# A change to a kernel

A Trainium2 kernel in raw Bass. Each change is traced through the code before it is run; then its result is given, and at the end why.

## The inputs

From the reference program:

~~~python
D_MODEL = 1024
BATCH = 1
SEQ = 128
DEPTH = 1
DEC_BATCH = 1
DEC_SEQ = 128
PAST_LEN = 128
GRID_W = 64
N_HEADS_ATT = 8
N_KV_HEADS = 2
GQA_GROUP = N_HEADS_ATT // N_KV_HEADS
DH_ATT = 64
D_ATT = N_HEADS_ATT * DH_ATT
ROPE_THETA = 10000.0
Q_BLOCK = 128
N_HEADS_M = 4
DH_M = 128
D_M = N_HEADS_M * DH_M
CHUNK = 128
D_MIX = D_ATT + D_M
N_GATE_COLS = 4 * N_HEADS_M
P_IN = D_ATT + 2 * N_KV_HEADS * DH_ATT + 4 * D_M + N_GATE_COLS
N_EXPERTS = 64
TOP_K = 8
N_GROUPS = 8
TOPK_GROUPS = 4
D_EXPERT = 256
ROUTED_SCALE = 2.5
TOKEN_BLOCK = 128
EPS = 1e-6
NEG_INIT = -1e30
kernel_name = "hybrid_mlstm_gqa_moe_diffusion_step"
_drawn_inputs = setup_inputs
def setup_inputs(seed: int = 0) -> dict:
    key = jax.random.key(seed)
    ks = jax.random.split(key, 32)
    nrm = lambda i, shape, s=1.0: jax.random.normal(ks[i], shape, jnp.float32) * s
    d = D_MODEL
    return {
        "x_prompt": nrm(0, (BATCH, SEQ, d)),
        "x_sample": nrm(1, (DEC_BATCH, DEC_SEQ, d)),
        "cache_attn_k": nrm(2, (DEC_BATCH, DEPTH, N_KV_HEADS, PAST_LEN, DH_ATT)),
        "cache_attn_v": nrm(3, (DEC_BATCH, DEPTH, N_KV_HEADS, PAST_LEN, DH_ATT)),
        "state_mlstm_c": nrm(4, (DEC_BATCH, DEPTH, 2, N_HEADS_M, DH_M, DH_M), 0.1),
        "state_mlstm_n": nrm(5, (DEC_BATCH, DEPTH, 2, N_HEADS_M, DH_M), 0.1),
        "state_mlstm_m": nrm(6, (DEC_BATCH, DEPTH, 2, N_HEADS_M), 0.5),
        "c": nrm(7, (DEC_BATCH, d)),
        "c_ctx": nrm(8, (d,)),
        "w_mod": nrm(9, (DEPTH, d, 6 * d), 0.3 * d ** -0.5),
        "b_mod": nrm(10, (DEPTH, 6 * d), 0.02),
        "norm1_w": 1.0 + nrm(11, (DEPTH, d), 0.05),
        "norm2_w": 1.0 + nrm(12, (DEPTH, d), 0.05),
        "w_in": nrm(13, (DEPTH, d, P_IN), d ** -0.5),
        "q_norm_w": 1.0 + nrm(14, (DEPTH, DH_ATT), 0.05),
        "k_norm_w": 1.0 + nrm(15, (DEPTH, DH_ATT), 0.05),
        "b_gates": nrm(16, (DEPTH, 2, 2, N_HEADS_M), 0.1) + jnp.array([0.0, 3.0], jnp.float32)[None, :, None, None],
        "m_norm_w": 1.0 + nrm(17, (DEPTH, D_M), 0.05),
        "w_out": nrm(18, (DEPTH, D_MIX, d), D_MIX ** -0.5),
        "router_w": nrm(19, (DEPTH, d, N_EXPERTS), d ** -0.5),
        "router_bias": nrm(20, (DEPTH, N_EXPERTS), 0.01),
        "w_gate": nrm(21, (DEPTH, N_EXPERTS, d, D_EXPERT), d ** -0.5),
        "w_up": nrm(22, (DEPTH, N_EXPERTS, d, D_EXPERT), d ** -0.5),
        "w_down": nrm(23, (DEPTH, N_EXPERTS, D_EXPERT, d), D_EXPERT ** -0.5),
        "ws_gate": nrm(24, (DEPTH, d, D_EXPERT), d ** -0.5),
        "ws_up": nrm(25, (DEPTH, d, D_EXPERT), d ** -0.5),
        "ws_down": nrm(26, (DEPTH, D_EXPERT, d), D_EXPERT ** -0.5),
    }
def setup_inputs(seed=0):
    import zlib
    import numpy as np
    out = dict(_drawn_inputs(seed))
    spreads = {}
    factors = {'cache_attn_k': 4.052,
     'cache_attn_v': 4.055,
     'state_mlstm_c': 5.06,
     'state_mlstm_n': 8.0,
     'state_mlstm_m': 7.33,
     'q_norm_w': 8.0,
     'm_norm_w': 8.0,
     'router_bias': 2.764}
    for name, (base, spread) in spreads.items():
        noise = np.random.default_rng([zlib.crc32(name.encode()), seed]).standard_normal(out[name].shape)
        drawn = base * np.exp(spread * noise) if base else spread * noise
        out[name] = __import__('jax').numpy.asarray(drawn.astype(out[name].dtype))
    for name, factor in factors.items():
        out[name] = (out[name] * factor).astype(out[name].dtype)
    return out
~~~

## The kernel

This version passes the check below. Parts that the changes do not touch are left out, as marked.

~~~python
from contextlib import ExitStack
import numpy as np
import concourse.bass as bass
from concourse import mybir
F32 = mybir.dt.float32
F32R = mybir.dt.float32r
I32 = mybir.dt.int32
ALU = mybir.AluOpType
ACT = mybir.ActivationFunctionType
AX = mybir.AxisListType
P = 128
NST = 2
D = 1024
KD = D // P
NH, NKV, DH = 8, 2, 64
GQ = NH // NKV
NM, DM = 4, 128
NE, TOPK, NG, TOPG = 64, 8, 8, 4
GE = NE // NG
FE = 256
JF = FE // P
# ... lines 22 to 30 left out
ROWS = 40
CAP = 64
ROUNDS = NST * P // CAP
EW = KD * FE
SLOT = 3 * EW
NSLOT = 4
# ... lines 37 to 39 left out
CH = 4096
def build(nc, t, o, overflow_at=CAP):
    ctx = ExitStack()
    with ctx:
        early = ExitStack()
        late = ExitStack()
        def sb(name, shape, dt=F32, where=ctx):
            return where.enter_context(nc.sbuf_tensor(name, shape, dt))
        def sem(name):
            return ctx.enter_context(nc.semaphore(name))
        def bc(ap, axis, shape):
            return ap.unsqueeze(axis).to_broadcast(shape)
        bank = [ctx.enter_context(nc.psum_tensor(f"bank{b}", [P, 512], F32)) for b in range(8)]
        filled = [sem(f"bank{b}_filled") for b in range(8)]
        drained = [sem(f"bank{b}_drained") for b in range(8)]
        def banks(text):
            return [(name, int(b), 1) for name, b in (item.split(":") for item in text.split())]
        plan = banks("rA0_0:4 rA0_1:5 cA0:6 xT0:0 xT1:1 xT2:2 xT3:3 rA1_0:7 rA1_1:4 cA1:5 "
# ... lines 58 to 61 left out
                     "qm1:7 km1:0 pv1:1 nd0_0:2 nd0_1:3 den0:4 st1:5 bm1_0:6 bm1_1:7 c0:0 c1:1 rg2_0:6 rg2_1:7 in_0:2 in_1:3 "
                     "gg1_0:4 gg1_1:5 gg1_2:6 gg1_3:7 nT:0 nd1_0:1 nd1_1:2 den1:3 hm0:4 y0_0:5 y0_1:6 hm1:7 "
# ... lines 64 to 67 left out
        where, fills, drains, before = {}, {}, {}, {}
# ... lines 69 to 74 left out
        def claim(name):
            if before[name]:
                nc.tensor.wait_ge(drained[where[name]], before[name])
            return bank[where[name]]
        def complete(name, ins):
            ins.then_inc(filled[where[name]], 1)
        def product(eng, name):
            eng.wait_ge(filled[where[name]], fills[name])
            return bank[where[name]]
# ... lines 84 to 91 left out
        ring = sb("ring", [P, NSLOT * SLOT])
# ... lines 93 to 102 left out
        ident = sb("ident", [P, P])
        ones = sb("ones", [P, P])
        ccol = sb("ccol", [P, NST, KD])
        cexp = sb("cexp", [P, NST, KD])
        crec = sb("crec", [P, NST, KD])
        csil = sb("csil", [P, KD, P // CT])
        bcol = sb("bcol", [P, 6, KD])
        ncol = sb("ncol", [P, 2, KD])
        modc = sb("modc", [P, 2, KD, NST])
        acol = sb("acol", [P, KD, NST])
        modc2 = sb("modc2", [P, 2, KD, NST])
        acol2 = sb("acol2", [P, KD, NST])
# ... lines 115 to 120 stand in the diff
        ptT = gb[:, :, :].rearrange("p a (h q) -> p a h q", h=NH)
        xlo = sb("xlo", [P, KD, NST * P], F32R, where=early)
        sq = sb("sq", [P, 640], where=early)
        ssq = sb("ssq", [P, 10], where=early)
# ... lines 125 to 150 stand in the diff
        dk = sb("dk", [P, 4 * NM, P], where=early)
        dec = dk[:, 0:2 * NM, :].rearrange("p (d h) q -> p d h q", d=2)
        kw = dk[:, 2 * NM:4 * NM, :].rearrange("p (d h) e -> p d h e", d=2)
        cst = proj[:, 0, QM:VM].rearrange("p (c e) -> p c e", e=DM)
        dens = sb("dens", [P, 4, 2 * NM], where=early)
        nst = sb("nst", [NH, P], where=early)
        hs = proj[:, :, QA:KA]
        og = proj[:, :, OM:PIN]
        mw = qT[:, :, :].rearrange("p a b -> p (a b)")
        hss = sb("hss", [P, 2, NM], where=early)
        early.close()
        ws = sb("ws", [P, SLOT], where=late)
        before_tok = sb("before_tok", [P, P], where=late)
        iota = sb("iota", [P, CAP], where=late)
        hhi = sb("hhi", [P, NST, KD, P], F32R, where=late)
        hlo = sb("hlo", [P, NST, KD, P], F32R, where=late)
        pone = sb("pone", [P, NST, 4, CAP], F32R, where=late)
        ptone = sb("ptone", [P, 2, NST * P], F32R, where=late)
        gslot = sb("gslot", [P, 2], where=late)
        xe = sb("xe", [P, KD, 4 * CAP], where=late)
        sil = sb("sil", [P, FE], where=late)
        act_e = sb("act_e", [P, FE], where=late)
        actT = sb("actT", [P, JF, 2 * CAP], where=late)
# ... lines 174 to 203 left out
        wsg_loaded, ws_loaded, rt_loaded = sem("wsg_loaded"), sem("ws_loaded"), sem("rt_loaded")
# ... lines 205 to 219 left out
        mw_loaded, state_out = sem("mw_loaded"), sem("state_out")
# ... lines 221 to 227 left out
        g_loaded = [sem(f"g_loaded{s}") for s in range(NSLOT)]
        u_loaded = [sem(f"u_loaded{s}") for s in range(NSLOT)]
        dn_loaded = [sem(f"dn_loaded{s}") for s in range(NSLOT)]
# ... lines 231 to 244 left out
        def chunk(c, *dims):
            return ring[:, (c % 4) * CH:(c % 4 + 1) * CH]
# ... lines 247 to 272 left out
        for i, parts in enumerate(loads):
            got[i % 4] += 16 * len(parts)
            need.append(got[i % 4])
        wout = ring[:, 4 * CH:4 * CH + 2 * CH].rearrange("p (k n) -> p k n", k=KD)
# ... lines 277 to 279 left out
        def proj_upper(c):
            w = CHUNKS[c][1]
            base = (c % 2) * CH
            return w_upper_over[:, base:base + KD * w].rearrange("p (k n) -> p k n", k=KD)
        def proj_rest(c):
            w = CHUNKS[c][1]
            base = (proj_chunk[c] % 4) * CH
            return w_rest_over[:, base:base + KD * w].rearrange("p (k n) -> p k n", k=KD)
# ... lines 288 to 295 left out
        def expert_tiles(s):
            base = s * SLOT
            return (ring[:, base:base + EW].rearrange("p (k f) -> p k f", k=KD),
                    ring[:, base + EW:base + 2 * EW].rearrange("p (k f) -> p k f", k=KD),
                    ring[:, base + 2 * EW:base + 3 * EW].rearrange("p (j n) -> p j n", j=JF))
# ... lines 301 to 305 left out
        def _(sp):
            def chunk_free(i):
                if isinstance(last_use[i], str):
                    product(sp, last_use[i])
                else:
                    sp.wait_ge(chunk_used, last_use[i])
            def load_chunk(i):
                if i >= 4:
                    chunk_free(i - 4)
                for src, off, w in loads[i]:
                    kk, n = src.shape[1], src.shape[2]
                    dst = chunk(i)[:, 0:kk * w].rearrange("p (k n) -> p k n", k=kk)[:, :, off:off + n]
                    sp.dma_start(dst, src).then_inc(chunk_loaded[i % 4], 16)
            sp.dma_start(ccol[:, 0, :], t["c_ctx"].rearrange("(p k) -> p k", k=KD)).then_inc(c_loaded, 16)
            sp.dma_start(ccol[:, 1, :], t["c"][0].rearrange("(p k) -> p k", k=KD)).then_inc(c_loaded, 16)
            for i in range(N_LOADS):
                if i == mod_first["A1"]:
                    sp.dma_start(xt[:, 0, :], t["x_prompt"][0]).then_inc(x_loaded, 16)
                    sp.dma_start(xt[:, 1, :], t["x_sample"][0]).then_inc(x_loaded, 16)
                if i == mod_first["g2"]:
# ... lines 326 to 355 stand in the diff
            with sp.Fori(0, NE // NSLOT - 1) as g:
                refill(g * NSLOT + NSLOT, g * (NSLOT // 2))
            sp.wait_ge(cnt_ready, 1)
            cnt = sp.value_load(cint[0:1, 0:1], min_val=0, max_val=NST * P)
            for r in range(1, ROUNDS):
                with sp.If(cnt > r * overflow_at):
                    with sp.Fori(0, NE // NSLOT) as g:
                        refill(g * NSLOT, g * (NSLOT // 2) + (r * NE - NSLOT) // 2)
            for i, (n, s) in enumerate(((1, 0), (1, 1), (0, 0), (0, 1))):
                w = slice(512 * n, 512 * n + 512)
                sp.wait_ge(final_ready[s], i // 2 + 1)
                sp.dma_start(o["y_sample" if s else "y_prompt"][0][:, w], outb[:, s, w]).then_inc(out_done, 16)
            sp.wait_ge(out_done, 64)
        @block.gpsimd
        def _(pool):
# ... lines 371 to 373 left out
            pool.affine_select(out=ident[:, :], in_=ident[:, :], compare_op=ALU.not_equal, fill=1.0, base=0,
# ... lines 375 to 377 left out
            for s in range(NST):
                for r in [P // CT * c + s for c in range(CT)] + [BROW]:
                    ins = pool.affine_select(out=pick[:, s, :], in_=pick[:, s, :], compare_op=ALU.not_equal, fill=1.0,
                                             base=-r, pattern=[[0, P]], channel_multiplier=1)
# ... lines 382 to 387 left out
            for j in range(2):
                pool.dma_start(kdup[:, 1, :, j, :], t["cache_attn_k"][0, 0].rearrange("h t d -> t h d")).then_inc(qk_loaded, 16)
            pool.dma_start(vcache[:, :, :], t["cache_attn_v"][0, 0].rearrange("h t d -> t h d")).then_inc(qk_loaded, 16)
# ... lines 391 to 393 left out
            for d in range(2):
                pool.dma_start(m0[32 * d + NM:32 * d + 2 * NM, :],
# ... lines 396 to 401 left out
            chain(pool.memset(mask[:, :, :], 0.0))
            pool.affine_select(out=mask[:, 0, :], in_=mask[:, 0, :], compare_op=ALU.is_ge, fill=NEG, base=0,
                               pattern=[[1, P]], channel_multiplier=-1).then_inc(const_masks, 1)
            pool.affine_select(out=mask[:, 1, :], in_=mask[:, 1, :], compare_op=ALU.is_ge, fill=NEG, base=0,
                               pattern=[[-1, P]], channel_multiplier=1).then_inc(const_masks, 1)
            pool.dma_start(n0r[:, :], t["state_mlstm_n"][0, 0].rearrange("a h d -> (a h) d")).then_inc(cm_loaded, 16)
            pool.dma_start(c0[:, :, :], t["state_mlstm_c"][0, 0].rearrange("a h d e -> d (a h) e")).then_inc(cm_loaded, 16)
            pool.wait_ge(kout_ready, 1)
            pool.dma_start(o["new_attn_k"][0, 0].rearrange("h t d -> t h d"),
                           proj[:, 0, KA:VA].rearrange("p (h d) -> p h d", h=NKV)).then_inc(state_out, 16)
            pool.dma_start(o["new_attn_v"][0, 0].rearrange("h t d -> t h d"),
                           proj[:, 0, VA:GT].rearrange("p (h d) -> p h d", h=NKV)).then_inc(state_out, 16)
            pool.wait_ge(rows_in, 1)
            for d in range(2):
                pool.dma_start(o["new_mlstm_m"][0, 0, d].rearrange("(h a) -> h a", a=1),
                               mlast[32 * d:32 * d + NM, 1:2]).then_inc(state_out, 16)
            product(pool, "s1_3")
# ... lines 419 to 422 left out
            pool.dma_start(o["new_mlstm_c"][0, 0].rearrange("a h d e -> d (a h) e"), cst[:, :, :]).then_inc(state_out, 16)
            evacuated(pool, "nT")
            pool.dma_start(o["new_mlstm_n"][0, 0].rearrange("a h d -> (a h) d"), nst[:, :]).then_inc(state_out, 16)
            pool.wait_ge(x1_ready, 4)
            pool.wait_ge(state_out, 16 * 6)
            chain(pool.memset(before_tok[:, :], 1.0))
            pool.affine_select(out=before_tok[:, :], in_=before_tok[:, :], compare_op=ALU.is_gt, fill=0.0, base=0,
                               pattern=[[1, P]], channel_multiplier=-1).then_inc(late_consts, 1)
            pool.iota(iota[:, :], [[1, CAP]], base=0, channel_multiplier=0,
                      allow_small_or_imprecise_dtypes=True).then_inc(late_consts, 1)
            chain(pool.memset(tri[:, :, :], 1.0))
            pool.affine_select(out=tri[:, :, :], in_=tri[:, :, :], compare_op=ALU.is_gt, fill=0.0, base=0,
                               pattern=[[1, NG], [-1, NG]], channel_multiplier=0).then_inc(late_consts, 1)
            for i, n in enumerate((1, 0)):
# ... lines 437 to 440 left out
        def _(pe):
            mm = nc.tensor.matmul
            def chunk_ready(i):
                pe.wait_ge(chunk_loaded[i % 4], need[i])
            def mod_rows(name):
                ps = [claim(f"r{name}_{n}") for n in range(2)]
                for a in range(2):
# ... lines 448 to 450 left out
                    for n in range(2):
                        for c in range(CT):
                            r = P // CT * c
                            ins = mm(ps[n][r:r + P // CT, :], csil[:, 4 * a + c, :], w[:, c, 512 * n:512 * n + 512],
# ... lines 455 to 459 left out
            def mod_columns(name, buf):
# ... lines 461 to 464 left out
                for k in range(KD):
                    ins = mm(ps[:, NST * k:NST * k + NST], rsb[0:BROW, buf, k::KD], pick[0:BROW, :, 0],
                             start=True, stop=True)
                complete(prod, ins)
            def mod_spread(name, buf):
# ... lines 470 to 472 left out
                for s in range(NST):
                    for n in range(2):
                        ps = claim(f"g{name}_{2 * s + n}")
                        ins = mm(ps[:, :], pick[:, s, :], rsb[:, buf, 512 * n:512 * n + 512], start=True, stop=True)
# ... lines 477 to 484 left out
            def project(c):
# ... lines 486 to 493 left out
                for s in range(NST):
                    ps = claim(f"pj{c}_{s}")
                    tok = slice(s * P, s * P + P)
                    for k in range(KD):
                        if c == 0:
                            if k % 4 == 0:
                                evacuated(pe, f"xT{s + k // 2}")
                            ins = mm(ps[:, 0:w], hT[:, k, tok], wv[:, k, :], start=(k == 0), stop=(k == KD - 1))
                            continue
                        mm(ps[:, 0:w], xhi[:, k, tok], proj_upper(c)[:, k, :], start=(k == 0), stop=False)
                        mm(ps[:, 0:w], xhi[:, k, tok], proj_rest(c)[:, k, :], start=False, stop=False)
                        ins = mm(ps[:, 0:w], xlo[:, k, tok], proj_upper(c)[:, k, :], start=False, stop=(k == KD - 1))
# ... lines 506 to 602 left out
            def m_initial():
                for d in range(2):
                    ps = claim(f"in_{d}")
                    for h in range(NM):
                        ins = mm(ps[:, h * DM:h * DM + DM], qmT[:, h, :], c0[:, d * NM + h, :], start=True, stop=True)
                    complete(f"in_{d}", ins)
            def m_out_transposes(s):
                pe.wait_ge(hm_ready, s + 1)
                ps = claim(f"hm{s}")
                for h in range(NM):
                    ins = nc.tensor.transpose(ps[:, h * P:h * P + P], hs[:, s, h * DM:h * DM + DM], ident[:, :])
# ... lines 614 to 627 left out
            for q in range(2):
                ins = nc.tensor.transpose(ps[0:ROWS, q * P:q * P + P], gi[:, q, :], ident[:, :])
# ... lines 630 to 637 left out
            for i, r in enumerate((3, 5, 6, 7)):
                nc.tensor.transpose(ps[:, i * ROWS:(i + 1) * ROWS], rows[:, r, :], ident[0:ROWS, 0:ROWS])
            ins = nc.tensor.transpose(ps[:, 4 * ROWS:4 * ROWS + NH], n0r[:, :], ident[0:NH, 0:NH])
# ... lines 641 to 674 left out
            for s in range(NST):
                evacuated(pe, f"hm{s}")
                for n in range(2):
                    ps = claim(f"y{s}_{n}")
                    tok, w = slice(s * P, s * P + P), slice(512 * n, 512 * n + 512)
                    for k in range(KD):
                        if (s, n, k) == (0, 1, KD - 3):
                            m_out_transposes(1)
                        mm(ps[:, :], mixed_hi[:, k, tok], wout_hi[:, k, w], start=(k == 0), stop=False)
                        mm(ps[:, :], mixed_hi[:, k, tok], wout_lo[:, k, w], start=False, stop=False)
                        ins = mm(ps[:, :], xlo[:, k, tok], wout_hi[:, k, w], start=False, stop=(k == KD - 1))
# ... lines 686 to 690 left out
            for s in range(NST):
                for k in range(KD):
                    if k % 4 == 0:
                        evacuated(pe, f"x2T{s + k // 2}")
                    ins = mm(ps[:, s * NE:(s + 1) * NE], hT[:, k, s * P:s * P + P], rw[:, k, :],
# ... lines 696 to 703 left out
            def shared_product(ps, off):
                w = ws[:, off:off + EW].rearrange("p (k f) -> p k f", k=KD)
                for j in range(JF):
                    for k in range(KD):
                        ins = mm(ps[:, j * 256:(j + 1) * 256], w[:, k, j::JF], hT[:, k, :], start=(k == 0), stop=(k == KD - 1))
                return ins
            pe.wait_ge(wsg_loaded, 16)
# ... lines 711 to 713 left out
            mm(ps[:, 0:NE], before_tok[:, :], chosen[:, 0, :], start=True, stop=True)
            mm(ps[:, NE:2 * NE], ones[:, :], chosen[:, 0, :], start=True, stop=False)
            mm(ps[:, NE:2 * NE], before_tok[:, :], chosen[:, 1, :], start=False, stop=True)
            mm(ps[:, 2 * NE:3 * NE], ones[:, :], chosen[:, 0, :], start=True, stop=False)
            ins = mm(ps[:, 2 * NE:3 * NE], ones[:, :], chosen[:, 1, :], start=False, stop=True)
            complete("pos", ins)
            acc = [[bank[0], bank[1]], [bank[2], bank[3]]]
            for name in ("hb1_0", "hb1_1", "sg"):
                evacuated(pe, name)
            def shared_up(gathers):
                pe.wait_ge(x_copied, gathers)
                pe.wait_ge(ws_loaded, 32)
                shared_product(bank[7], EW).then_inc(su_filled, 1)
                pe.wait_ge(sact_ready, 1)
            def shared_down():
                wd = ws[:, 2 * EW:].rearrange("p (j n) -> p j n", j=JF)
                for s in range(NST):
                    for n in range(2):
                        for j in range(JF):
                            mm(acc[s][n][:, :], sact[:, j, s * P:s * P + P], wd[:, j, 512 * n:512 * n + 512],
                               start=False, stop=False, skip_group_check=True)
            def gather(q, group):
                if q == 0:
                    pe.wait_ge(one_ready, group + 1)
                    pe.wait_ge(posm_ready, 1)
                if q == 3:
                    pe.wait_ge(x_copied, group * 4 + 1)
                ps = bank[(7, 4, 5, 7)[q]]
                for k in range(2):
                    for i, (s, h) in enumerate(((0, hhi), (0, hlo), (1, hhi), (1, hlo))):
                        ins = mm(ps[:, k * 256:k * 256 + 256], h[:, s, 2 * q + k, :],
                                 pone[:, s, :, :].rearrange("p a b -> p (a b)"), start=(i == 0), stop=(i == 3))
                ins.then_inc(x_filled, 1)
            def slots_to_tokens(par, e):
                ps = bank[6 - par]
                one = [pone[:, s, 2 * par:2 * par + 2, :].rearrange("p a b -> p (a b)").bitcast(F32) for s in range(NST)]
                for s in range(NST):
                    nc.tensor.transpose(ps[:, s * P:s * P + P], one[s], ident[:, :])
# ... lines 752 to 774 stand in the diff
                    pe.wait_ge(y_hi, n_pair * 2 + (i + 1))
                    pe.wait_ge(y_lo, n_pair * 2 + (i + 1))
                    for s in range(NST):
                        for y in (yhi, ylo):
                            ins = mm(acc[s][n][:, :], ptone[:, par, s * P:s * P + P], y[:, n, :],
                                     start=(first and y is yhi), stop=False, skip_group_check=True)
                ins.then_inc(c_used, 1)
            def down(par, n_pair, n_load, group, last):
                for i, n in enumerate((1, 0)):
                    if i == 0:
                        for j in range(2):
                            pe.wait_ge(dn_loaded[2 * par + j], n_load * 16 + 16)
                        pe.wait_ge(a_copied, n_pair + 1)
                        if par == 0:
                            pe.wait_ge(t_copied, n_pair + 2)
                        elif not last:
                            pe.wait_ge(x_copied, group * 4 + 7)
                    for f in range(JF):
                        for j in range(2):
                            wdn = expert_tiles(2 * par + j)[2]
                            ins = mm(bank[4 + n][j * CAP:(j + 1) * CAP, :], actT[:, f, j * CAP:(j + 1) * CAP],
                                     wdn[:, f, 512 * n:512 * n + 512], start=(f == 0), stop=(f == JF - 1))
                    ins.then_inc(y_filled, 1)
            def activations_turned(n_pair):
                pe.wait_ge(e_act, n_pair + 1)
                for f in range(JF):
                    ins = nc.tensor.transpose(bank[6][:, f * P:f * P + P], act_e[:, f::JF], ident[:, :])
                ins.then_inc(a_filled, 1)
            def group_of_four(e, n_pair, group, n_load, before=True, starts=False, last=False):
                gate_up(0, n_pair, n_load, group)
                if before:
                    combine(1, n_pair - 1)
# ... lines 807 to 813 stand in the diff
                activations_turned(n_pair + 1)
                if not last:
                    for q in range(1, 4):
                        gather(q, group + 1)
                pe.wait_ge(a_copied, n_pair + 2)
                if not last:
                    slots_to_tokens(0, e + 4)
                down(1, n_pair + 1, n_load, group, last)
            def all_pairs(r):
                pairs, groups = r * (NE // 2), r * (NE // 4)
                if r == 0:
                    pe.wait_ge(hhi_ready, 1)
# ... lines 826 to 843 left out
                group_of_four(4 * g, 2 * g + pairs, g + groups, g + groups, last=True)
# ... lines 845 to 854 left out
        def _(act):
# ... lines 856 to 870 left out
            def layer_input(prefix, a, b):
                for n in (1, 3):
                    ps = product(act, f"{prefix}{n}")
# ... lines 874 to 878 left out
            def copy_out(name, dst, cols_=slice(0, 512), src_shape=None, **kw_):
                ps = product(act, name)
# ... lines 881 to 884 left out
            def rows_out(name, buf):
                ps = product(act, f"r{name}_1")
# ... lines 887 to 896 left out
            def upper_weights(c):
                act.wait_ge(chunk_loaded[proj_chunk[c] % 4], need[proj_chunk[c]])
                if c > 2:
                    product(act, f"pj{c - 2}_1")
# ... lines 901 to 904 left out
            def softmax_exp(s):
                nk = (s + 1) * P
                per = 512 // nk
                for h in range(NH):
# ... lines 909 to 914 left out
                    ins = A(pw[:, h * nk:(h + 1) * nk], bank[where[name]][:, (h % per) * nk:(h % per + 1) * nk], ACT.Exp,
                            bias=mx[:, s, h:h + 1], scale=DH ** -0.5, accum_out=rs[:, s, h:h + 1])
# ... lines 917 to 933 left out
            A(rows[:, 1, :], rows[:, 1, :], ACT.Exp, scale=-1.0).then_inc(lf_exp, 1)
            act.wait_ge(lf_exp, 1)
            A(rows[:, 1, :], rows[:, 1, :], ACT.Ln, bias=1.0).then_inc(lf_ln, 1)
# ... lines 937 to 940 left out
            for d in range(2):
                r0 = 32 * d
                A(rows[r0:r0 + 8, 5, :], rows[r0:r0 + 8, 3, :], ACT.Exp, bias=mlast[r0:r0 + 8, 0:1])
            A(rows[:, 6, :], rows[:, 6, :], ACT.Exp, scale=-1.0)
            A(rows[:, 7, :], rows[:, 4, :], ACT.Exp, bias=m0[:, :]).then_inc(rows_exp, 1)
# ... lines 946 to 950 left out
            copy_out("qm0", qmT[:, :, :].rearrange("p a b -> p (a b)"))
# ... lines 952 to 955 left out
            copy_out("st0", stS[:, :, :].rearrange("p a b -> p (a b)"))
            proj_out(5)
            product(act, "cM0")
# ... lines 959 to 966 left out
            def heads_transposed(s):
                ps = product(act, f"hm{s}")
                drain(f"hm{s}", A(mixed_hi[:, 4:8, s * P:s * P + P], ps[:, :].rearrange("p (a b) -> p a b", a=4), ACT.Copy))
            def upper_wout(half):
                if half == 0:
                    act.wait_ge(wout_loaded, 16)
                    product(act, "rm1_1")
# ... lines 974 to 979 left out
            copy_out("qm1", qmT[:, :, :].rearrange("p a b -> p (a b)"))
# ... lines 981 to 984 left out
            copy_out("st1", stS[:, :, :].rearrange("p a b -> p (a b)"))
# ... lines 986 to 990 left out
            for d in range(2):
                copy_out(f"c{d}", cst[:, NM * d:NM * d + NM, :].rearrange("p a b -> p (a b)"))
            product(act, "cM1")
            rows_out("g2", 1)
            for d in range(2):
                ps = product(act, f"in_{d}")
                for h in range(NM):
                    ins = A(kw[:, d, h, :], ps[:, h * DM:h * DM + DM], ACT.Copy,
                            scale=cols[:, 3, 32 * d + NM + h:32 * d + NM + h + 1])
                drain(f"in_{d}", ins)
            for i in range(4):
                copy_out(f"gg1_{i}", gb[:, i // 2, 512 * (i % 2):512 * (i % 2) + 512])
            heads_transposed(0)
            head_root(1)
            heads_transposed(1)
            token_norm(1)
            act.wait_ge(x1_ready, 4)
            for i in range(4):
                copy_out(f"gg2_{i}", gb[:, i // 2, 512 * (i % 2):512 * (i % 2) + 512])
            layer_input("x2T", acol2, modc2)
            ps = product(act, "rt")
            A(sc[:, :, :].rearrange("p s e -> p (s e)"), ps[:, 0:2 * NE], ACT.Sigmoid).then_inc(score_ready, 1)
            act.wait_ge(score_ready, 1)
            act.sem_inc(drained[where["rt"]], 1)
            for s in range(NST):
                for a in range(2):
                    ps = product(act, f"hb{s}_{a}")
                    drain(f"hb{s}_{a}", A(hhi[:, s, 4 * a:4 * a + 4, :], ps[:, :].rearrange("p (a b) -> p a b", a=4), ACT.Copy))
            ps = product(act, "sg")
            drain("sg", A(ssil[:, :, :], ps[:, :].rearrange("p (a b) -> p a b", a=JF), ACT.Silu))
            def gathered(group):
                for q in range(4):
                    act.wait_ge(x_filled, group * 4 + (q + 1))
                    A(xe[:, 2 * q:2 * q + 2, :], bank[(7, 4, 5, 7)[q]][:, :].rearrange("p (a b) -> p a b", a=2),
                      ACT.Copy).then_inc(x_copied, 1)
            def pair(par, n_pair, group, last=False):
                act.wait_ge(e_filled, n_pair + 1)
                A(sil[:, :], bank[6][:, 0:FE], ACT.Silu).then_inc(e_silu, 1)
                if par == 1 and not last:
                    gathered(group + 1)
                for i, n in enumerate((1, 0)):
                    act.wait_ge(y_filled, n_pair * 2 + (i + 1))
                    A(yhi[:, n, :], bank[4 + n][:, :], ACT.Copy, scale=gslot[:, par:par + 1]).then_inc(y_hi, 1)
            def all_pairs(r):
                pairs, groups = r * (NE // 2), r * (NE // 4)
                gathered(groups)
                with act.Fori(0, NE // 4 - 1) as it:
                    for par in range(2):
                        pair(par, it * 2 + (par + pairs), it + groups)
                for par in range(2):
                    pair(par, NE // 2 - 2 + par + pairs, groups + NE // 4 - 1, last=True)
# ... lines 1042 to 1049 left out
        def _(dve):
# ... lines 1051 to 1067 left out
            def rows_out(name, buf):
                ps = product(dve, f"r{name}_0")
                drain(f"r{name}_0", V.tensor_copy(rsb[0:BROW, buf, 0:512], ps[0:BROW, :]))
            def mod_vector(name, q, j, mc):
                ps = product(dve, name)
# ... lines 1073 to 1079 left out
            def layer_input(prefix, a, b):
                for n in (0, 2):
                    ps = product(dve, f"{prefix}{n}")
# ... lines 1083 to 1102 left out
            def proj_out(c):
                lo, w = CHUNKS[c]
                ps = product(dve, f"pj{c}_0")
                drain(f"pj{c}_0", V.tensor_copy(proj[:, 0, lo:lo + w], ps[:, 0:w]))
            def qk_norm(s):
# ... lines 1108 to 1110 left out
                qh = qk.rearrange("p (h d) -> p h d", d=DH)
                chain(V.tensor_tensor(sq[:, :], qk, qk, ALU.mult))
                chain(V.tensor_reduce(ssq[:, :], sq[:, :].rearrange("p (h d) -> p h d", d=DH), AX.X, ALU.add))
                V.tensor_scalar(ssq[:, :], ssq[:, :], 1.0 / DH, EPS, ALU.mult, ALU.add).then_inc(qk_ms, 1)
                dve.wait_ge(qk_sd, s + 1)
                chain(V.reciprocal(rsq[:, :], rsq[:, :]))
                chain(V.tensor_tensor(qh, qh, bc(rsq[:, :], 2, [P, 10, DH]), ALU.mult))
                if s == 0:
                    dve.wait_ge(qk_loaded, 16 * 6)
                V.tensor_tensor(qh[:, 0:NH, :], qh[:, 0:NH, :], bc(wqk[:, 0, :], 1, [P, NH, DH]), ALU.mult)
                chain(V.tensor_tensor(qh[:, NH:10, :], qh[:, NH:10, :], bc(wqk[:, 1, :], 1, [P, NKV, DH]), ALU.mult))
                if s == 0:
                    V.sem_inc(kout_ready, 1)
                else:
# ... lines 1125 to 1132 left out
                    chain(V.tensor_tensor(qh, qh, bc(rope[:, 0, :], 1, [P, 10, DH]), ALU.mult))
                    chain(V.tensor_tensor(qk, qk, sq[:, :], ALU.add))
                    dve.wait_ge(filled[where["ak0"]], fills["ak0"])
                for j in range(2):
                    ins = V.tensor_copy(kdup[:, 0, :, j, :], qh[:, NH:10, :])
                ins.then_inc(qk_ready, 1)
            def mixed_rest(name, s):
                ps = product(dve, name)
# ... lines 1141 to 1144 left out
            def gate_rows():
                ps = product(dve, "gatesT")
                V.tensor_copy(rows[:, 0, :], ps[0:ROWS, 0:P])
                drain("gatesT", V.tensor_copy(rows[:, 2, :], ps[0:ROWS, P:2 * P]))
                evacuated(dve, "gatesT")
                V.scalar_tensor_tensor(out=rows[:, 1, :], in0=rows[:, 2, :], scalar=-1.0, in1=rows[:, 2, :],
                                       op0=ALU.mult, op1=ALU.max).then_inc(lf_abs, 1)
            def gate_scans():
                dve.wait_ge(lf_ln, 1)
                chain(V.scalar_tensor_tensor(out=rows[:, 1, :], in0=rows[:, 2, :], scalar=0.0, in1=rows[:, 1, :],
                                             op0=ALU.min, op1=ALU.subtract))
                one = ones[0:8, :]
                V.tensor_tensor_scan(rows[0:8, 2, :], one, rows[0:8, 1, :], 0.0, ALU.mult, ALU.add)
                chain(V.tensor_tensor_scan(rows[32:40, 2, ::-1], ones[32:40, :], rows[32:40, 1, ::-1], 0.0, ALU.mult, ALU.add))
                chain(V.tensor_tensor(rows[:, 3, :], rows[:, 0, :], rows[:, 2, :], ALU.subtract))
                dve.wait_ge(ml_loaded, 48)
                V.tensor_tensor_scan(rows[0:8, 4, :], rows[0:8, 3, :], rows[0:8, 3, :], m0[0:8, :], ALU.max, ALU.max)
                chain(V.tensor_tensor_scan(rows[32:40, 4, ::-1], rows[32:40, 3, ::-1], rows[32:40, 3, ::-1], m0[32:40, :],
# ... lines 1163 to 1168 left out
                V.tensor_copy(mlast[32:40, 0:1], rows[32:40, 4, 0:1]).then_inc(rows_in, 1)
# ... lines 1170 to 1201 left out
            def decay_scores(s):
                evacuated(dve, f"st{s}")
                for d in range(2):
                    dve.wait_ge(dexp_ready, 2 * s + d + 1)
                    V.tensor_tensor(dec[:, d, :, :], dec[:, d, :, :], stS[:, :, :], ALU.mult).then_inc(d_ready, 1)
            def heads_out(s):
# ... lines 1208 to 1224 left out
                if s == 1:
                    for d in range(2):
                        evacuated(dve, f"in_{d}")
                        ps = product(dve, f"nd{s}_{d}")
                        chain(V.tensor_tensor(kw[:, d, :, :], kw[:, d, :, :], ps[:, :].rearrange("p (h e) -> p h e", h=NM), ALU.add))
                tmp = sq[:, 0:512].rearrange("p (h e) -> p h e", h=NM)
                out = hs[:, s, :].rearrange("p (h e) -> p h e", h=NM)
                for d in range(2):
                    num = product(dve, f"nd{s}_{d}")[:, :].rearrange("p (h e) -> p h e", h=NM) if s == 0 else kw[:, d, :, :]
                    ins = V.tensor_tensor(out if d == 0 else tmp, num, bc(dens[:, 3, 4 * d:4 * d + 4], 2, [P, NM, DM]), ALU.mult)
# ... lines 1235 to 1245 left out
                V.tensor_scalar(hss[:, 0, :], hss[:, 0, :], 1.0 / DM, EPS, ALU.mult, ALU.add).then_inc(h_ms, 1)
                dve.wait_ge(h_sd, s + 1)
                chain(V.reciprocal(hss[:, 1, :], hss[:, 1, :]))
                chain(V.tensor_tensor(out, out, bc(hss[:, 1, :], 2, [P, NM, DM]), ALU.mult))
# ... lines 1250 to 1254 left out
            V.memset(rows[:, :, :], 0.0)
# ... lines 1256 to 1274 left out
            qh1 = qk1.rearrange("p (h d) -> p h d", d=DH)
            chain(V.tensor_tensor(sq[:, :], qk1, qk1, ALU.mult))
            chain(V.tensor_reduce(ssq[:, :], sq[:, :].rearrange("p (h d) -> p h d", d=DH), AX.X, ALU.add))
            V.tensor_scalar(ssq[:, :], ssq[:, :], 1.0 / DH, EPS, ALU.mult, ALU.add).then_inc(qk_ms, 1)
# ... lines 1279 to 1281 left out
            ps = product(dve, "ak0")
            for g in range(NKV):
                ins = V.tensor_copy(kT[:, g, 0, :], ps[:, 2 * g * P:2 * g * P + P])
# ... lines 1285 to 1288 left out
            ps = product(dve, "cols")
            V.tensor_copy(cols[:, :, :].rearrange("p a b -> p (a b)"), ps[:, 0:4 * ROWS])
            drain("cols", V.tensor_copy(n0c[:, :], ps[:, 4 * ROWS:4 * ROWS + NH]))
            dve.wait_ge(qk_sd, 2)
            chain(V.reciprocal(rsq[:, :], rsq[:, :]))
            chain(V.tensor_tensor(qh1, qh1, bc(rsq[:, :], 2, [P, 10, DH]), ALU.mult))
            V.tensor_tensor(qh1[:, 0:NH, :], qh1[:, 0:NH, :], bc(wqk[:, 0, :], 1, [P, NH, DH]), ALU.mult)
            chain(V.tensor_tensor(qh1[:, NH:10, :], qh1[:, NH:10, :], bc(wqk[:, 1, :], 1, [P, NKV, DH]), ALU.mult))
# ... lines 1297 to 1303 left out
            chain(V.tensor_tensor(qh1, qh1, bc(rope[:, 0, :], 1, [P, 10, DH]), ALU.mult))
            chain(V.tensor_tensor(qk1, qk1, sq[:, :], ALU.add))
            for j in range(2):
                ins = V.tensor_copy(kdup[:, 0, :, j, :], qh1[:, NH:10, :])
# ... lines 1308 to 1310 left out
            copy_out("ak1", kT[:, :, :, :].rearrange("p a b c -> p (a b c)"))
            ps = product(dve, "km0")
            drain("km0", V.tensor_scalar(kmT[:, :, :].rearrange("p a b -> p (a b)"), ps[:, :], DM ** -0.5, None, ALU.mult))
# ... lines 1314 to 1320 left out
            product(dve, "pj5_1")
            evacuated(dve, "cols")
            for d in range(2):
                for h in range(NM):
                    V.tensor_scalar(kw[:, d, h, :], proj[:, 0, KM + h * DM:KM + h * DM + DM],
                                    cols[:, 1, 32 * d + h:32 * d + h + 1], DM ** -0.5, ALU.mult, ALU.mult)
# ... lines 1327 to 1334 left out
            ps = product(dve, "km1")
            drain("km1", V.tensor_scalar(kmT[:, :, :].rearrange("p a b -> p (a b)"), ps[:, :], DM ** -0.5, None, ALU.mult))
# ... lines 1337 to 1345 left out
            ps = product(dve, "nT")
            drain("nT", V.tensor_copy(nst[:, :], ps[0:NH, 0:P]))
            dve.wait_ge(o_sig, 2)
            mixed_rest("hm0", 0)
            heads_out(1)
            mixed_rest("hm1", 1)
            for s in range(NST):
                for n in range(2):
                    evacuated(dve, f"gg1_{2 * s + n}")
                    ps = product(dve, f"y{s}_{n}")
                    w = slice(512 * n, 512 * n + 512)
                    ins = V.tensor_tensor(gb[:, s, w], ps[:, :], gb[:, s, w], ALU.mult)
                    drain(f"y{s}_{n}", ins)
                    evacuated(dve, f"y{s}_{n}")
                    V.tensor_tensor(xt[:, s, w], xt[:, s, w], gb[:, s, w], ALU.add).then_inc(x1_ready, 1)
            token_norm(1)
            layer_input("x2T", acol2, modc2)
            dve.wait_ge(score_ready, 1)
            dve.wait_ge(late_consts, 3)
            chain(V.tensor_tensor(bi[:, :, :], sc[:, :, :], bc(rb[:, :], 1, [P, NST, NE]), ALU.add))
            for s in range(NST):
                for g in range(NG):
                    ins = V.max(b8[:, s, g, :], bi[:, s, g * GE:(g + 1) * GE])
            chain(ins)
            chain(V.tensor_tensor(gs[:, :, :], b8[:, :, :, 0], b8[:, :, :, 1], ALU.add))
            for s in range(NST):
                mine = bc(gs[:, s, :], 2, [P, NG, NG])
                other = bc(gs[:, s, :], 1, [P, NG, NG])
                V.tensor_tensor(gcmp[:, 0, :, :], other, mine, ALU.is_gt)
                chain(V.tensor_tensor(gcmp[:, 1, :, :], other, mine, ALU.is_equal))
                chain(V.tensor_tensor(gcmp[:, 1, :, :], gcmp[:, 1, :, :], tri[:, :, :], ALU.mult))
                chain(V.tensor_tensor(gcmp[:, 0, :, :], gcmp[:, 0, :, :], gcmp[:, 1, :, :], ALU.add))
# ... lines 1378 to 1387 left out
            for s in range(NST):
                for a in range(2):
                    ps = product(dve, f"hb{s}_{a}")
# ... lines 1391 to 1397 left out
            def one_hots(e):
                V.tensor_tensor(pone[:, :, :, :].rearrange("p s e c -> p e s c"),
                                bc(iota[:, :], 1, [P, 8, CAP]).rearrange("p (a b) c -> p a b c", a=4),
                                bc(posm[:, bass.ds(e, 4), :], 3, [P, 4, NST, CAP]), ALU.is_equal).then_inc(one_ready, 1)
            ps = product(dve, "pos")
# ... lines 1403 to 1419 left out
            def turned(par, n_pair):
                ps = bank[6 - par]
                dve.wait_ge(t_filled, n_pair + 1)
                V.tensor_copy(ptone[:, par, :], ps[:, 0:256])
                V.tensor_copy(gslot[0:CAP, par:par + 1], ps[0:CAP, 256:257])
                V.tensor_copy(gslot[CAP:P, par:par + 1], ps[CAP:P, 257:258]).then_inc(t_copied, 1)
            def pair(par, e, n_pair, last=False):
                dve.wait_ge(e_silu, n_pair + 1)
                V.tensor_tensor(act_e[:, :], bank[6][:, FE:2 * FE], sil[:, :], ALU.mult).then_inc(e_act, 1)
                dve.wait_ge(a_filled, n_pair + 1)
                V.tensor_copy(actT[:, :, :].rearrange("p a b -> p (a b)"), bank[6][:, 0:JF * 2 * CAP]).then_inc(a_copied, 1)
                if par == 0 or not last:
                    turned(1 - par, n_pair + 1)
                for i, n in enumerate((1, 0)):
                    dve.wait_ge(y_hi, n_pair * 2 + (i + 1))
                    V.scalar_tensor_tensor(out=ylo[:, n, :], in0=bank[4 + n][:, :], scalar=gslot[:, par:par + 1],
                                           in1=yhi[:, n, :].bitcast(F32), op0=ALU.mult, op1=ALU.subtract).then_inc(y_lo, 1)
                if par == 0 and not last:
                    one_hots(e + 4)
            def shared_act():
                dve.wait_ge(su_filled, 1)
                evacuated(dve, "sg")
                V.tensor_tensor(sact[:, :, :], bank[7][:, :].rearrange("p (a b) -> p a b", a=JF), ssil[:, :, :],
                                ALU.mult).then_inc(sact_ready, 1)
            def all_pairs(r):
                pairs = r * (NE // 2)
                if r:
                    dve.wait_ge(one_ready, r * (NE // 4))
                    V.tensor_scalar(posm[:, :, :], posm[:, :, :], -float(CAP), None, ALU.add).then_inc(posm_ready, 1)
# ... lines 1449 to 1452 left out
                for lo, hi in [(0, SPANS[0][1])] + SPANS[1:]:
                    if r == 0 and lo == SPANS[1][0]:
                        shared_act()
                    with dve.Fori(lo, hi) as it:
                        for par in range(2):
                            pair(par, it * 4, it * 2 + (par + pairs))
                for par in range(2):
                    pair(par, NE - 4, NE // 2 - 2 + par + pairs, last=True)
# ... lines 1461 to 1468 left out
            for n in (1, 0):
                for s in range(NST):
                    w = slice(512 * n, 512 * n + 512)
                    V.tensor_tensor(outb[:, s, w], bank[2 * s + n][:, :], gb[:, s, w], ALU.mult).then_inc(scaled, 1)
# ... lines 1473 to 1475 left out
_OUTS = [("y_prompt", (1, P, D)), ("y_sample", (1, P, D)), ("new_attn_k", (1, 1, NKV, P, DH)),
         ("new_attn_v", (1, 1, NKV, P, DH)), ("new_mlstm_c", (1, 1, 2, NM, DM, DM)),
         ("new_mlstm_n", (1, 1, 2, NM, DM)), ("new_mlstm_m", (1, 1, 2, NM))]
def rope_table():
    tok = np.arange(P)
    nf = DH // 4
    inv = np.float32(THETA) ** (-np.arange(nf, dtype=np.float32) / nf)
    table = np.zeros((P, 2, 2, 2, nf), np.float32)
    for axis, where in enumerate((tok // GRID_W, tok % GRID_W)):
# ... lines 1485 to 1487 left out
    return table.reshape(P, 2, DH)
# ... lines 1489 to 1504 left out
~~~

## The check

Each version is built for the chip and then run in the instruction-level simulator with its race detector on. The run must end, and the outputs must be finite and agree with the reference within bounds. A version can fail by a data race, a semaphore race, a deadlock, NaN or inf, wrong values, a read of memory that it has not written, or a refusal by the build. The simulator fills memory that was never written with NaN and refuses most reads of bytes that still belong to an earlier tile.

## Change 1, to the kernel above

~~~diff
--- before.py
+++ after.py
@@ -115,6 +115,15 @@
         ss = sb("ss", [P, 2, NST])
         rstd = sb("rstd", [P, 2, NST])
         xn = sb("xn", [P, KD * NST * P])
+        kdup = sb("kdup", [P, 2, NKV, 2, DH], where=early)
+        vcache = sb("vcache", [P, NKV, DH], where=early)
+        kT = sb("kT", [P, NKV, 2, P], where=early)
+        rows = sb("rows", [ROWS, 8, P], where=early)
+        c0 = sb("c0", [P, 2 * NM, DM], where=early)
+        mask = sb("mask", [P, 2, P], where=early)
+        qmT = sb("qmT", [P, NM, P], where=early)
+        kmT = sb("kmT", [P, NM, P], where=early)
+        stS = sb("stS", [P, NM, P], where=early)
         proj = sb("proj", [P, NST, PIN], where=early)
         xnv = xn[:, :].rearrange("p (s k q) -> p s k q", s=NST, k=KD)
         pw = xn
@@ -125,26 +134,17 @@
         rsq = sb("rsq", [P, 10], where=early)
         wqk = sb("wqk", [P, 2, DH], where=early)
         rope = sb("rope", [P, 2, DH], where=early)
-        kdup = sb("kdup", [P, 2, NKV, 2, DH], where=early)
-        vcache = sb("vcache", [P, NKV, DH], where=early)
         qT = sb("qT", [P, GQ, P], where=early)
-        kT = sb("kT", [P, NKV, 2, P], where=early)
         mx = sb("mx", [P, NST, NH], where=early)
         rs = sb("rs", [P, NST, NH], where=early)
         rr = sb("rr", [P, NST, NH], where=early)
         bg = sb("bg", [P, 2, 2, NM], where=early)
         gi = sb("gi", [P, 2, ROWS], where=early)
-        rows = sb("rows", [ROWS, 8, P], where=early)
         m0 = sb("m0", [ROWS, 1], where=early)
         mlast = sb("mlast", [ROWS, 2], where=early)
         cols = sb("cols", [P, 4, ROWS], where=early)
         n0r = sb("n0r", [NH, P], where=early)
         n0c = sb("n0c", [P, NH], where=early)
-        c0 = sb("c0", [P, 2 * NM, DM], where=early)
-        mask = sb("mask", [P, 2, P], where=early)
-        qmT = sb("qmT", [P, NM, P], where=early)
-        kmT = sb("kmT", [P, NM, P], where=early)
-        stS = sb("stS", [P, NM, P], where=early)
         over_dk = ExitStack()
         xhi = sb("xhi", [P, KD, NST * P], F32R, where=over_dk)
         over_dk.close()
@@ -326,30 +326,41 @@
                     product(sp, "pj5_1")
                     sp.dma_start(wout, t["w_out"][0].rearrange("(k p) n -> p k n", p=P)).then_inc(wout_loaded, 16)
                 load_chunk(i)
-            def load_gate_up(s, e):
+            def load_gate(s, e):
                 sp.dma_start(ring[:, s * SLOT:s * SLOT + EW], gate_dram[e]).then_inc(g_loaded[s], 16)
+            def load_up(s, e):
                 sp.dma_start(ring[:, s * SLOT + EW:s * SLOT + 2 * EW], up_dram[e]).then_inc(u_loaded[s], 16)
             def load_down(s, e):
                 sp.dma_start(ring[:, s * SLOT + 2 * EW:(s + 1) * SLOT], down_dram[e]).then_inc(dn_loaded[s], 16)
             for i in range(N_LOADS - 4, N_LOADS):
                 chunk_free(i)
-            load_gate_up(0, 0)
+            load_gate(0, 0)
+            load_gate(1, 1)
+            load_up(0, 0)
             load_down(0, 0)
+            product(sp, "den1")
+            sp.dma_start(ws[:, 0:EW], t["ws_gate"][0].rearrange("(p k) f -> p (k f)", k=KD)).then_inc(wsg_loaded, 16)
+            sp.dma_start(ws[:, EW:2 * EW], t["ws_up"][0].rearrange("(p k) f -> p (k f)", k=KD)).then_inc(ws_loaded, 16)
             product(sp, "y1_1")
             sp.wait_ge(state_out, 16 * 6)
             sp.wait_ge(drained[where["y1_1"]], drains["y1_1"])
+            load_up(1, 1)
+            load_down(1, 1)
+            for s in (2, 3):
+                load_gate(s, s)
+            for s in (2, 3):
+                load_up(s, s)
+            for s in (2, 3):
+                load_down(s, s)
             sp.wait_ge(x1_ready, 4)
-            sp.dma_start(ws[:, 0:EW], t["ws_gate"][0].rearrange("(p k) f -> p (k f)", k=KD)).then_inc(wsg_loaded, 16)
-            for s in range(1, NSLOT):
-                load_gate_up(s, s)
-                load_down(s, s)
-            sp.dma_start(ws[:, EW:2 * EW], t["ws_up"][0].rearrange("(p k) f -> p (k f)", k=KD)).then_inc(ws_loaded, 16)
             sp.dma_start(ws[:, 2 * EW:3 * EW], t["ws_down"][0].rearrange("(p j) n -> p (j n)", j=JF)).then_inc(ws_loaded, 16)
             def refill(e0, done):
                 for pr in range(NSLOT // 2):
                     sp.wait_ge(e_filled, done + (pr + 1))
                     for s in (2 * pr, 2 * pr + 1):
-                        load_gate_up(s, e0 + s)
+                        load_gate(s, e0 + s)
+                    for s in (2 * pr, 2 * pr + 1):
+                        load_up(s, e0 + s)
                     sp.wait_ge(y_filled, done * 2 + (2 * pr + 2))
                     for s in (2 * pr, 2 * pr + 1):
                         load_down(s, e0 + s)
@@ -752,23 +763,19 @@
                 for s in range(NST):
                     ins = mm(ps[:, 256:258], one[s], gate[:, s, bass.ds(e, 2)], start=(s == 0), stop=(s == 1))
                 ins.then_inc(t_filled, 1)
-            def gate_up(par, n_pair, n_load, group, apart=False):
+            def gate_up(par, n_pair, n_load, group):
                 if par == 0:
                     pe.wait_ge(x_copied, group * 4 + 4)
                     pe.wait_ge(t_copied, n_pair + 1)
-                for part in ((0, 1), (1, 2)) if apart else ((0, 2),):
+                for part, loaded in enumerate((g_loaded, u_loaded)):
                     for j in range(2):
-                        if part[0] == 0:
-                            pe.wait_ge(g_loaded[2 * par + j], n_load * 16 + 16)
-                        if part[1] == 2:
-                            pe.wait_ge(u_loaded[2 * par + j], n_load * 16 + 16)
+                        pe.wait_ge(loaded[2 * par + j], n_load * 16 + 16)
                     for k in range(KD):
                         for j in range(2):
-                            base = (2 * par + j) * SLOT
-                            w = ring[:, base:base + 2 * EW].rearrange("p (g k f) -> p k g f", g=2, k=KD)
+                            w = expert_tiles(2 * par + j)[part]
                             slots = slice((2 * par + j) * CAP, (2 * par + j + 1) * CAP)
-                            ins = mm(bank[6][j * CAP:(j + 1) * CAP, part[0] * FE:part[1] * FE], xe[:, k, slots],
-                                     w[:, k, part[0]:part[1], :], start=(k == 0), stop=(k == KD - 1))
+                            ins = mm(bank[6][j * CAP:(j + 1) * CAP, part * FE:(part + 1) * FE], xe[:, k, slots],
+                                     w[:, k, :], start=(k == 0), stop=(k == KD - 1))
                 ins.then_inc(e_filled, 1)
             def combine(par, n_pair, first=False):
                 for i, n in enumerate((1, 0)):
@@ -807,7 +814,7 @@
                 activations_turned(n_pair)
                 slots_to_tokens(1, e + 2)
                 down(0, n_pair, n_load, group, last)
-                gate_up(1, n_pair + 1, n_load, group, apart=last)
+                gate_up(1, n_pair + 1, n_load, group)
                 combine(0, n_pair, starts)
                 if not last:
                     gather(0, group + 1)
~~~

### Trace

1. The diff, in order.
 - Allocation: `kdup`, `vcache`, `kT`, `rows`, `c0`, `mask`, `qmT`, `kmT` and `stS` move ahead of `proj` in `early`. Sizes are unchanged.
 - Second allocation hunk: their old lines go, so `proj`, `xlo`, `sq`, `qT` and the small tensors shift.
 - sp: `load_gate_up` splits into `load_gate` and `load_up`. `load_gate(1, 1)` moves before the y products. The `ws` gate and up loads move behind `product(sp, "den1")`. Slot 1's up and down and slots 2 and 3 move before `x1_ready`.
 - `refill`: both gates, then both ups.
 - `gate_up`: always two parts, bank 6 columns 0:256 and 256:512. The parameter `apart` disappears, and the call follows.

2. Which bytes does `ws` cover now? In fp32 words from the base of `early`: `kdup` 0–512, `vcache` 512–640, `kT` 640–1152, `rows` 1152–2176 (reserved on all partitions), `c0` 2176–3200, `mask` 3200–3456, `qmT` 3456–3968, `kmT` 3968–4480, `stS` 4480–4992, and `proj` from 4992. EW is 8*256 = 2048 and SLOT is 6144. `ws` is first in `late`, so it starts at the same base. Its gate part is 0–2048, up 2048–4096, down 4096–6144. The early loads therefore touch `kdup` through the first 128 words of `kmT`, and none of `proj`, `sq` or `qT`.

3. Is every reader of 0–4096 finished when `product(sp, "den1")` passes? The wait is on bank 3's fill count, raised by a TensorE instruction. The Trainium skill's TensorE page says matmuls start and complete in program order, so earlier PE reads are finished.
 - `qmT` and `c0`: the printed reader is `m_initial`. `in_1` uses bank 3 just before `den1` in the plan, so its fill precedes.
 - `kmT`: read by the `st1` product. Its result goes to `stS`, then `decay_scores(1)`, then `dec`, which feeds the numerators of token block 1.
 - `kdup`, `kT`, `vcache`: the key transposes, scores and `pv1` precede in the plan.

4. Readers on the other engines. `rows` is read by ScalarE's `Exp` lines and by DVE's scans. These end before `rows_exp`, and the transposes of rows 3, 5, 6, 7 consume the result into `cols`. Both engines' queues are FIFO, and the later products depend on `cols`. `mask` belongs with the decay work of `bm1`, whose exponentials raise `dexp_ready` before `d_ready`. The printed code of `heads_out(1)` touches `kw`, `dens`, `sq`, `hs` and `hss`, all outside 0–4096. The full bodies of the `bm` and `den` work are left out; nothing printed reads these nine tensors after `den1`.

5. Is there an unfinished DMA in this range? Cache loads of `kdup` and `vcache` carry `qk_loaded`, waited for at `16 * 6`. `c0` carries `cm_loaded`; its PE wait is in left-out lines. The state output DMAs read `proj`, `mlast`, `cst` and `nst`, all at or beyond 4992. `mlast` is not in the moved list that precedes `proj`. No output DMA reads the early `ws` bytes.

6. The down part, 4096–6144, covers the rest of `kmT`, `stS` and 1152 words of `proj`, including part of `hs` for block 0. It is issued after `state_out` reaches 96 (two attention DMAs, two m DMAs, one c, one n: six times 16) and after `x1_ready` reaches 4. Four x1 updates follow all y products, hence the head transposes. That access is ordered by `sp.wait_ge(x1_ready, 4)`.

7. What does the shift do to the other `late` tensors? From word 6144 on they overlay a different mix of `proj`, `xlo` and `sq`. `before_tok` is written after Pool's `x1_ready` and `state_out` waits; `hhi` is written after `x2T`. The total before `dk` is unchanged, so `dk` and `xhi` stay put. `mw` remains a view of `qT`, wherever that moves.

8. Is ring 6144–8192 free for `load_gate(1, 1)`? Chunks are 4096 words: this is the upper half of chunk 1. The preceding loop calls `chunk_free` for the last four loads, covering all four chunks. Slot 0 (0–6144) already enters chunk 1 at this point. The remaining question is `wout_hi`, 8192 words whose placement is left out. `wout` itself lies at 16384–24576. The new load stops at exactly 8192, or 2*CH, so a copy in chunks 2 and 3 would be untouched; the printed lines neither contradict nor prove that placement.

9. Slots 1 to 3 otherwise cover 8192–24576, including `wout`. Their new position follows `product(sp, "y1_1")` and its `drained` wait. `y1_1` is the last y product, and the completion order of PE closes the reads of `wout_hi` and `wout_lo`. The removed `x1_ready` guard protected `xt` and `gb` work, neither in the ring.

10. Can sp stall in a cycle at `den1`? Every chunk and `wout` has been issued before it. `den1` needs no `ws` or expert data. PE first needs `wsg_loaded` after routing, and the early expert tiles later still. The fill semaphore only grows, so no increment is missed.

11. Counts. `wsg_loaded` gets 16. `ws_loaded` gets two increments of 16 and PE waits for 32, the full total, so sharing it exposes no partial landing. First loads give each `g_loaded[s]`, `u_loaded[s]` and `dn_loaded[s]` 16 once. PE waits for `n_load * 16 + 16`: 16 at group 0, 32 at group 1, 256 at group 15. Slot 1's gate is loaded once only, since the later loops contain slots 2 and 3 plus separate up and down for slot 1.

12. `refill`: for g = 0, `e_filled` 1 frees slots 0 and 1, and 2 frees slots 2 and 3; a middle trip, g = 7, needs 15 and 16; the last, g = 14, needs 29 and 30. That semaphore rises on the last up matmul, so both gate and up are read by then. The down loads keep their `y_filled` waits.

13. `gate_up`: `expert_tiles(...)[part]` gives base 0 or EW, each `[P, 8, 256]`, the same bytes as the old g index. Part 0 runs k = 0..7 for j = 0 and 1, then part 1 does. Could the second part's `start=True` destroy part 0? The Trainium skill's PSUM page says `first_mm` clears bits over bank times written quadrants, not data. Part 0's sums are finished and receive no more matmuls. For j, partitions 0–63 and 64–127 are different quadrants, so the interleaved groups do not disturb each other. Output is 256 columns, within a bank.

14. Does another engine touch bank 6 between parts? ScalarE waits for `e_filled`, raised once per call by the final matmul. Before par 0, `t_copied` guards the previous `ptone` copy; before par 1, `down(0)` has waited for `a_copied`. The printed call passes no `apart`.

15. Weighing: no printed line yields a race, a missed count or a stall. The riskiest new access is the ws up DMA over `c0`, `mask` and `qmT`, closed by `product(sp, "den1")` with PE completion order and the dependency of `den1` on the decay work. Next is `load_gate(1, 1)`, where the unseen place of `wout_hi` leaves residual risk. The forecast is a pass.

Verdict before the run: it passes the check (chance of passing: 87 in 100).

### Result

The version failed with a data race.

~~~text
RaceCondition: Single-core race (core 0)
WRITE(hhi) without proper synchronization with prior op READ(proj) that updates state_out to 80, but this WRITE only waited on state_out >= 64. The prior op is SDMA packets on SWDGE queue 0 (qPoolDynamic) engines 0,1,2,3,4,5,6,7,8,9,10,11,12,13,14,15 (#20 on engine 0).
Prior Instruction I-475 :  PL DMACopy wait:S[bank1_drained]>=10 out=[dt.float32@out_new_mlstm_c_set:[[128, 128], [16384, 8], [1, 128]]] in=[dt.float32@proj_set+784:[[5664, 128], [128, 8], [1, 128]]] queue=qPoolDynamic mode=Copy oob_is_err=True cce_op=AluOpType.bypass single_packet=False ant_dge_precooked=False  update:S[state_out]+=16
Current Instruction I-6034 : ACT Activation wait:S[bank6_filled]>=12 out=[dt.float32r@hhi_set:[[2048, 128], [1, 512]]] in=[dt.float32@bank6_set:[[512, 128], [1, 512]], 0, 1, 0] func=ActivationFunctionType.Copy  update:S[bank6_drained]++1
~~~

## Trying a fix

The fifth `state_out` DMA, `new_mlstm_c`, reads `cst` and raises the count from 64 to 80. ScalarE's `hhi` copy had observed only 64; its own wait is `bank6_filled` >= 12. Moving nine tensors ahead of `proj` puts `proj` at word 4992. With the message's offset 784, `cst` fills 5776–6800, while `hhi`, after `ws`, `before_tok` and `iota`, fills 6336–8384. Formerly `proj` ended at 5664, below `hhi`. Step 7 took `x2T` as sufficient, but that orders compute, not this DMA's read. The repair needs ScalarE to wait for 96, the total of all six DMAs, before its first `hhi` write. The other late tensors on `cst`, namely `ws`, `before_tok` and `iota`, already follow that wait on sp or Pool. This keeps the new layout and loads.

~~~diff
--- before.py
+++ after.py
@@ -1020,4 +1020,5 @@
             act.wait_ge(score_ready, 1)
             act.sem_inc(drained[where["rt"]], 1)
+            act.wait_ge(state_out, 16 * 6)
             for s in range(NST):
                 for a in range(2):
~~~

The added wait precedes all four `hhi` copies in ScalarE's queue and counts every state output. No cycle appears: those DMAs need only earlier work, and Pool already waits for 96 without needing `hhi`. `hlo` follows DVE's wait for three `late_consts`, which Pool raises after 96. No count or space total changes. The remaining risk is another shifted overlay among left-out late tensors, reached only after this point; a pass is expected. Chance of passing: 87 in 100.

The patched version passed the check.

The pass confirms that the missing order was ScalarE's. The patch cures the fault, though the patched version was not run on a chip. It gives up overlapping the `hhi` copies with the state outputs, the sixth, from `nst`, included; the new layout and loads stay. The wait stands directly ahead of the `hb` loop, which holds the first `hhi` copy.

## Why change 1 failed

The Trainium skill's DMA page says that only the full completion increment shows that a DMA's data has landed. `state_out` collects six DMAs, and nothing printed orders the sixth after the end of the fifth, so at 80 the sixth's increments may stand in for the fifth's. A writer over `cst` must therefore be ordered after 96, by its own wait or through another engine.

Before the change, `cst` lay at words 784 to 1808, inside the gate part of `ws`, and sp issued that load after its own wait for 96. The move took `cst` out from under that guard; Pool's wait for 96 before `late_consts` did not order ScalarE.

A chip could thus export overwritten state; how likely that timing is was not run.

The trace in hindsight. Step 7 went wrong in taking "`hhi` is written after `x2T`", true in itself, as enough. It noted that `late` tensors from 6144 overlay a different mix, yet computed no interval for `hhi`. `x2T` follows computation, while the reader of `cst` is a DMA tracked by `state_out`.

Step 5 tested that DMA only against the "early `ws` bytes". The printed `cst = proj[:, 0, QM:VM]` with the reference's widths puts it at 512 + 256 + 16 = 784 within `proj`, and the printed lines of `def _(act)` held no wait on `state_out`. No printed line waits for the 64 that the message names; that order comes through lines left out.

Step 6 named part of `hs` under the down weights but missed `cst` words 5776 to 6144; the wait for 96 does protect those. Step 9 called the `x1_ready` guard removed and said that it had protected `xt` and `gb` work. The wait stays in place: the ring loads moved ahead of it, while the down part of `ws` remains behind it. Before the change it had also held back all of `ws`, which then lay over `proj`.

Step 15 carried the gap of step 7 into "no printed line yields a race", and its list of the riskiest accesses left out the `hhi` copies.

To carry over. When a change moves an allocation under an overlay, compute the new interval of every later tenant against every access that may still be open, DMA reads and writes included. Then check that each writer is ordered after the end of that access, which for a DMA is its full completion count, and not only the engine that already waits.
